# One hybrid layer step: mLSTM, sliding-window attention and gated feed-forward

A Trainium2 kernel in raw Bass, and a series of changes to it. Each change is traced through the code, then its result is given.

The kernel runs in stages: `project` multiplies the input by 22 weight slabs, `gates`, `prompt` and `sample` form the mLSTM and sliding-window heads, and `layer` applies the output projection, two normalisations and the gated feed-forward. Each weight slab is loaded by the sync engine into one of two `raw` slots, rounded by the scalar engine into `whi`, and reduced to its remainder `wlo` by GpSimd. The tensor engine then adds three products per chunk into PSUM banks, which the vector engine evacuates, with the scalar engine reading the gate banks for `silu` in `layer`. `layer` walks five token groups of 416 columns, with four `acc` banks and 68 slabs per group. Semaphores with running totals, such as `lo_done`, `slab_done`, `evac` and `h_split`, order the engines.

## The inputs

The reference program's inputs, by name, type and shape:

~~~text
x_prompt: float32 [1, 2048, 1024]
x_sample: float32 [8, 4, 1024]
state_mlstm_C: float32 [1, 8, 4, 128, 128]
state_mlstm_n: float32 [1, 8, 4, 128]
state_mlstm_m: float32 [1, 8, 4]
cache_swa_k: float32 [1, 8, 128, 2, 64]
cache_swa_v: float32 [1, 8, 128, 2, 64]
w_in: float32 [1, 1024, 2824]
b_igate: float32 [1, 4]
b_fgate: float32 [1, 4]
ml_norm_g: float32 [1, 512]
swa_sinks: float32 [1, 8]
rel_bias: float32 [32, 8]
w_out: float32 [1, 1024, 1024]
ln1_g: float32 [1, 1024]
ln1_b: float32 [1, 1024]
w_ffn_in: float32 [1, 1024, 5632]
w_ffn_out: float32 [1, 2816, 1024]
ln2_g: float32 [1, 1024]
ln2_b: float32 [1, 1024]
~~~

## The kernel

This version passes the check below. Parts that the changes do not touch are left out, as marked.

~~~python
from contextlib import ExitStack
import numpy as np
import concourse.bass as bass
from concourse import mybir
F32 = mybir.dt.float32
F32R = mybir.dt.float32r
ALU = mybir.AluOpType
ACT = mybir.ActivationFunctionType
AX = mybir.AxisListType
P = 128
D = 1024
KD = D // P
SEQ = 2048
DB, DT = 8, 4
NS = DB * DT
NT = SEQ + NS
NG = 5
TG = NT // NG
TOK = 104
NTT = TG // TOK
H = 4
C = 128
NC = SEQ // C
J = 4
W = 128
PAST = 128
FF = 2816
KF = FF // P
HALF = KF // 2
NPROJ = 22
MQ, MK, MV, MO, SQ, SK, SV = 0, 4, 8, 12, 16, 20, 21
QD, KD_SWA = H * P, 64
ML_SCALE = float(P) ** -0.5
SWA_SCALE = 64.0 ** -0.5
ALPHA = 2.0 ** 0.25
LN_EPS = 1e-5
NORM_EPS = 1e-6
CAP = 15.0
NEG = -1e30
HJ = 384
# ... lines 41 to 50 left out
class Store:
    def __init__(self, nc, ctx):
        self.nc, self.ctx = nc, ctx
    def sb(self, name, shape, dt=F32):
        return self.ctx.enter_context(self.nc.sbuf_tensor(name, shape, dt))
    def ps(self, name, shape):
        return self.ctx.enter_context(self.nc.psum_tensor(name, shape, F32))
    def sem(self, name):
        return self.nc.alloc_semaphore(name)
def project(nc, io):
    with ExitStack() as ctx:
        m = Store(nc, ctx)
        XK, XR = KD // 2, 3
        xh = m.sb("xh", [P, KD, NT], F32R)
        xl = m.sb("xl", [P, KD, NT], F32R)
        xraw = m.sb("xraw", [P, XR, XK, TG])
        graw = m.sb("graw", [P, KD, P])
        raw = m.sb("raw", [P, 2, KD, P])
        whi = m.sb("whi", [P, 2, KD, P], F32R)
        wlo = m.sb("wlo", [P, 2, KD, P], F32R)
        ghi = m.sb("ghi", [P, KD, P], F32R)
        glo = m.sb("glo", [P, KD, P], F32R)
        out = m.sb("out", [P, 2, NT])
        grow = m.sb("grow", [8, 2, TG])
        acc = [m.ps(f"acc{i}", [P, 512]) for i in range(8)]
        x_in = [m.sem(f"p_x_in{r}") for r in range(XR)]
        x_hi = m.sem("p_x_hi")
        x_split = m.sem("p_x_split")
        g_zero = m.sem("p_g_zero")
        g_in = m.sem("p_g_in")
        g_hi = m.sem("p_g_hi")
        g_split = m.sem("p_g_split")
        raw_in = [m.sem(f"p_raw_in{s}") for s in range(2)]
        hi_done = [m.sem(f"p_hi{s}") for s in range(2)]
        lo_done = [m.sem(f"p_lo{s}") for s in range(2)]
        acc_full = m.sem("p_acc_full")
        acc_free = m.sem("p_acc_free")
        out_free = [m.sem(f"p_out_free{s}") for s in range(2)]
        g_stored = [m.sem(f"p_g_stored{s}") for s in range(2)]
        ITER = NPROJ // 2
        FIRST = 3 * NG
        block = ctx.enter_context(nc.Block())
        def half(t, h):
            return t[:, h % 2 * XK:h % 2 * XK + XK, h // 2 * TG:h // 2 * TG + TG]
        @block.sync
        def _(sp):
            def load(i, s):
                sp.dma_start(raw[:, s], io["wA"][bass.ds(i * 2 + s, 1)].rearrange("a p k n -> (a p) k n")).then_inc(raw_in[s], 16)
            def load_x(h):
                sp.dma_start(xraw[:, h % XR], io["xT"][h // 2, :, h % 2 * XK:h % 2 * XK + XK]).then_inc(x_in[h % XR], 16)
            def store(i, s, tiles=None):
                sp.wait_ge(acc_free, tiles or (i * 2 + s + 2) * NG)
                sp.wait_ge(g_in, 16)
                sp.dma_start(io["projT"][bass.ds(i * 2 + s, 1)].rearrange("a p n -> (a p) n"),
                             out[:, s]).then_inc(out_free[s], 16)
            def store_gates(g):
                sp.wait_ge(acc_free, 3 * g + 1)
                sp.dma_start(io["gateT"][:, g * TG:g * TG + TG], grow[:, g % 2]).then_inc(g_stored[g % 2], 16)
            load_x(0)
            sp.wait_ge(g_zero, 1)
            sp.dma_start(graw[:, :, 0:8], io["wG"]).then_inc(g_in, 16)
            load_x(1)
            for s in range(2):
                load(0, s)
            load_x(2)
            for h in range(XR, 2 * NG):
                sp.wait_ge(x_split, h - XR + 1)
                load_x(h)
                if h >= 5 and h % 2:
# ... lines 120 to 125 left out
            for s in range(2):
                store(0, s, FIRST)
            with sp.Fori(2, ITER) as i:
                for s in range(2):
                    sp.wait_ge(lo_done[s], i)
                    sp.wait_ge(g_in, 16)
                    load(i, s)
                for s in range(2):
                    store(i - 1, s)
            for s in range(2):
                store(ITER - 1, s)
            for s in range(2):
                sp.wait_ge(g_stored[s], (NG + 1 - s) // 2 * 16)
            for s in range(2):
                sp.wait_ge(out_free[s], 16 * (ITER + 1))
        @block.scalar
        def _(act):
            def round_x(h):
                act.wait_ge(x_in[h % XR], h // XR * 16 + 16)
                nc.scalar.activation(half(xh, h), xraw[:, h % XR], ACT.Copy).then_inc(x_hi, 1)
            round_x(0)
            act.wait_ge(g_in, 16)
            nc.scalar.activation(ghi[:], graw[:], ACT.Copy).then_inc(g_hi, 1)
            round_x(1)
            for s in range(2):
                act.wait_ge(raw_in[s], 16)
                nc.scalar.activation(whi[:, s], raw[:, s], ACT.Copy).then_inc(hi_done[s], 1)
            for h in range(2, 2 * NG):
                round_x(h)
            for s in range(2):
                act.wait_ge(raw_in[s], 32)
                act.wait_ge(acc_full, FIRST - 1 + s)
                nc.scalar.activation(whi[:, s], raw[:, s], ACT.Copy).then_inc(hi_done[s], 1)
            with act.Fori(2, ITER) as i:
                for s in range(2):
                    act.wait_ge(raw_in[s], i * 16 + 16)
                    act.wait_ge(acc_full, (i * 2 + s) * NG)
                    act.wait_ge(g_in, 16)
                    nc.scalar.activation(whi[:, s], raw[:, s], ACT.Copy).then_inc(hi_done[s], 1)
        @block.gpsimd
        def _(pool):
            nc.gpsimd.memset(graw[:], 0.0).then_inc(g_zero, 1)
            pool.wait_ge(g_hi, 1)
            nc.gpsimd.tensor_tensor(glo[:], graw[:], ghi[:].bitcast(F32), ALU.subtract).then_inc(g_split, 1)
            with pool.Fori(0, ITER) as i:
                for s in range(2):
                    pool.wait_ge(hi_done[s], i + 1)
                    nc.gpsimd.tensor_tensor(wlo[:, s], raw[:, s], whi[:, s].bitcast(F32),
                                            ALU.subtract).then_inc(lo_done[s], 1)
        @block.tensor
        def _(pe):
            def product(bank, hi, lo, g, halves=False):
                for k in range(KD):
                    if halves and k % XK == 0:
                        pe.wait_ge(x_split, 2 * g + k // XK + 1)
                    xs = slice(g * TG, (g + 1) * TG)
                    pe.matmul(acc[bank][:, 0:TG], hi[:, k], xh[:, k, xs], start=(k == 0), stop=False)
                    pe.matmul(acc[bank][:, 0:TG], hi[:, k], xl[:, k, xs], start=False, stop=False)
                    last = pe.matmul(acc[bank][:, 0:TG], lo[:, k], xh[:, k, xs], start=False, stop=(k == KD - 1))
                last.then_inc(acc_full, 1)
            pe.wait_ge(g_split, 1)
            for g in range(NG):
                for j, (hi, lo) in enumerate(((ghi, glo), *((whi[:, s], wlo[:, s]) for s in range(2)))):
                    t = 3 * g + j
                    if g == 0 and j:
                        pe.wait_ge(lo_done[j - 1], 1)
                    if t >= 6:
                        pe.wait_ge(acc_free, t - 5)
                    product(2 + t % 6, hi, lo, g, halves=(j == 0))
            with pe.Fori(1, ITER) as i:
                for s in range(2):
                    pe.wait_ge(lo_done[s], i + 1)
                    for g in range(NG):
                        n = s * NG + g
                        pe.wait_ge(acc_free, i * (2 * NG) + NG + n - 1)
                        product((n + NG) % 2, whi[:, s], wlo[:, s], g)
        @block.vector
        def _(dve):
            def split_x(h):
                dve.wait_ge(x_hi, h + 1)
                nc.vector.tensor_tensor(half(xl, h), xraw[:, h % XR], half(xh, h).bitcast(F32),
                                        ALU.subtract).then_inc(x_split, 1)
            for s in range(2):
                dve.sem_inc(out_free[s], 16)
            split_x(0)
            split_x(1)
            for g in range(NG):
                if g < NG - 1:
                    split_x(2 * g + 2)
                    split_x(2 * g + 3)
                for j in range(3):
                    t = 3 * g + j
                    if j == 0 and g >= 2:
                        dve.wait_ge(g_stored[g % 2], g // 2 * 16)
                    dve.wait_ge(acc_full, t + 1)
                    if j == 0:
                        nc.vector.tensor_copy(grow[:, g % 2], acc[2 + t % 6][0:8, 0:TG]).then_inc(acc_free, 1)
                    else:
                        nc.vector.tensor_copy(out[:, j - 1, g * TG:(g + 1) * TG], acc[2 + t % 6][:, 0:TG]).then_inc(acc_free, 1)
            with dve.Fori(1, ITER) as i:
                for s in range(2):
                    dve.wait_ge(out_free[s], i * 16 + 16)
                    for g in range(NG):
                        n = s * NG + g
                        dve.wait_ge(acc_full, i * (2 * NG) + NG + n + 1)
                        nc.vector.tensor_copy(out[:, s, g * TG:(g + 1) * TG],
                                                     acc[(n + NG) % 2][:, 0:TG]).then_inc(acc_free, 1)
def gates(nc, io, keep):
    cols, bias, bias_prev, ident = keep["cols"], keep["bias"], keep["bias_prev"], keep["ident"]
    with ExitStack() as ctx:
# ... lines 236 to 265 left out
        EXT, CAPPED_BIAS, ONE_MORE, MAXIMA, EXPONENTS, U, TURNED = 2, 4, 5, 21, 26, 27, 30
        SIGMOIDS, LOGS, EXP_M, SCALES = 3, 4, 5, 7
        @block.sync
        def _(sp):
            for dst, src in ((relb[:], io["rel_bias"]), (onehot[:], io["c_onehot"]), (outside[:], io["c_outside"]),
                             (gi[:], io["gateT"][0:H]), (gf[:], io["gateT"][H:2 * H]),
                             (small[:, 0:1], io["b_ig"]), (small[:, 1:2], io["b_fg"]), (m0[:], io["m0"]),
                             (anti[:], io["c_anti"]), (repl[:], io["c_repl"]), (smask[:], io["c_smask"])):
                sp.dma_start(dst, src).then_inc(loaded, 16)
            sp.wait_ge(dve_s, EXT)
            sp.dma_start(io["ext"], ext[:]).then_inc(ext_out, 16)
            sp.wait_ge(ext_out, 16)
            e = io["ext"].tensor
            sp.dma_start(hank[:], bass.AP(tensor=e, offset=0, ap=[[1, P], [HJ, 8], [1, 2 * W]])).then_inc(ext_in, 16)
            for g in range(2):
                for t in range(DT):
                    sp.dma_start(srow[g * 16 + t * J:g * 16 + t * J + J, :],
                                 bass.AP(tensor=e, offset=g * J * HJ + 127 - t, ap=[[HJ, J], [1, 132]])).then_inc(ext_in, 16)
            sp.wait_ge(act_s, SCALES)
            sp.dma_start(io["xsT"], xs[:]).then_inc(stored, 16)
            sp.dma_start(io["p_m"], run[:, SEQ - 1:SEQ]).then_inc(stored, 16)
            sp.dma_start(io["s_m"], m_last[:]).then_inc(stored, 16)
            sp.wait_ge(stored, 48)
        @block.gpsimd
        def _(pool):
            nc.gpsimd.memset(ue[:], 0.0).then_inc(pool_s, 1)
            nc.gpsimd.memset(start[:], 1.0).then_inc(pool_s, 1)
            pool.wait_ge(pool_s, 2)
            nc.gpsimd.memset(start[:, 0:SEQ:C], 0.0).then_inc(pool_s, 1)
            nc.gpsimd.memset(mprev[:], 0.0).then_inc(pool_s, 1)
        @block.scalar
        def _(act):
            a = Steps(act, act_s)
            act.wait_ge(dve_s, CAPPED_BIAS)
            a(nc.scalar.activation(gi[:], gi[:], ACT.Tanh, scale=1 / CAP, bias=small[:, 2:3]))
            a(nc.scalar.activation(gf[:], gf[:], ACT.Tanh, scale=1 / CAP, bias=small[:, 3:4]))
            a(nc.scalar.activation(gf[:], gf[:], ACT.Exp, scale=-CAP))
            act.wait_ge(dve_s, ONE_MORE)
            a(nc.scalar.activation(gf[:], gf[:], ACT.Ln))
            act.wait_ge(dve_s, MAXIMA)
            a(nc.scalar.activation(ue[32:32 + H], run[:], ACT.Exp, scale=-1.0))
            act.wait_ge(dve_s, EXPONENTS)
            a(nc.scalar.activation(xs[:, 1, 0:SEQ], xs[:, 1, 0:SEQ], ACT.Exp))
            a(nc.scalar.activation(xs[:, 1, SEQ:NT], xs[:, 1, SEQ:NT], ACT.Exp))
# ... lines 310 to 368 left out
        def _(pe):
            q = lambda ins: ins.then_inc(pe_s, 1)
            pe.wait_ge(loaded, 16 * 11)
            q(pe.matmul(ps[0:8, 0, 0:HJ], relb[:], onehot[:], start=True, stop=True))
            pe.wait_ge(act_s, EXP_M)
            pe.wait_ge(dve_s, U)
            pe.wait_ge(keep["ident_in"], 16)
            for i in range(3):
                for c in range(8 * i, min(8 * i + 8, NC + 1)):
                    n = C if c < NC else NS
                    last = pe.transpose(pt[0:n, i, (c - 8 * i) * 64:(c - 8 * i + 1) * 64],
                                        ue[:, c * C:c * C + n], ident[0:64, 0:64])
                q(last)
            pe.wait_ge(ext_in, 16 * 9)
            pe.wait_ge(dve_s, TURNED)
            for i in range(4):
                q(pe.matmul(ps[:, i, :], anti[:], hank[:, 2 * i:2 * i + 2, :], start=True, stop=True))
            q(pe.matmul(pt[:, 0, 0:132], repl[:], srow[:], start=True, stop=True))
def prompt(nc, io, keep):
    cols, bias, bias_prev, ident = keep["cols"], keep["bias"], keep["bias_prev"], keep["ident"]
    with ExitStack() as ctx:
# ... lines 390 to 436 left out
        S = {n: m.sem("c_" + n) for n in names}
        each = dict.fromkeys(names, 1) | dict.fromkeys(("win", "p_turned", "nmx_ready", "p_exp", "pt_copied"), 4)
        dve_s = m.sem("c_dve")
        DVE_STEPS = 13
        AHEAD = 2
# ... lines 442 to 447 left out
        def _(sp):
            def load(c, s):
# ... lines 450 to 454 left out
                sp.dma_start(xs[:, s].rearrange("p h w n -> p (h w) n"),
                             bass.AP(tensor=io["xsT"].tensor, offset=c * C, ap=[[0, P], [NT, 2 * H], [1, C]])).then_inc(loaded[s], 16)
            def store(c, s):
                sp.dma_start(io["mixT"][:, :, bass.ds(c * C, C)].rearrange("t p n -> p t n"), mix[:, s]).then_inc(mix_out[s], 16)
            for dst, src in ((causal[:], io["c_causal"]), (sinks[:], bass.AP(tensor=io["sinks"].tensor, offset=0, ap=[[0, P], [1, 8]])), (gml[:], io["g_ml"])):
                sp.dma_start(dst, src).then_inc(const_in, 16)
            for s in range(2):
                load(s, s)
            sp.dma_start(io["p_k"], io["projT"][SK, :, SEQ - W:SEQ]).then_inc(kv_out, 16)
            sp.dma_start(io["p_v"], io["projT"][SV, :, SEQ - W:SEQ]).then_inc(kv_out, 16)
            with sp.Fori(0, NC // 2 - 1) as i:
                for s in range(2):
                    wait(sp, "st_ready", 2 * i + s)
                    wait(sp, "eo_ready", 2 * i + s)
                    sp.wait_ge(const_in, 48)
                    load(2 * i + 2 + s, s)
                    wait(sp, "chunk_done", 2 * i + s)
                    sp.wait_ge(const_in, 48)
                    store(2 * i + s, s)
            for s in range(2):
# ... lines 475 to 484 left out
        def _(pool):
            nc.gpsimd.memset(state[:], 0.0).then_inc(zeroed, 1)
            nc.gpsimd.memset(vs[:], 0.0).then_inc(zeroed, 1)
            nc.gpsimd.memset(vaug[:], 1.0).then_inc(zeroed, 1)
            nc.gpsimd.memset(ones[:], 1.0).then_inc(zeroed, 1)
            for n in names:
                pool.sem_inc(S[n], 1)
            for s in range(2):
                pool.sem_inc(mix_out[s], 16)
            pool.wait_ge(const_in, 48)
            pool.wait_ge(zeroed, 4)
            def chunk(i, s):
                c = 2 * i + s
                pool.wait_ge(loaded[s], i * 64 + 64)
                wait(pool, "d_exp", c, 0)
                nc.gpsimd.tensor_tensor(expo[:], xs[:, s, :, 0], causal[:].unsqueeze(1).broadcast_to([P, H, C]),
                                        ALU.add).then_inc(S["e_ready"], 1)
                wait(pool, "out_ml", c, 0)
                nc.gpsimd.tensor_tensor(qs[:], inp[:, s, MQ:MQ + 4], xs[:, s, :, 1], ALU.mult).then_inc(S["qs_ready"], 1)
                wait(pool, "eo_ready", c)
                nc.gpsimd.tensor_tensor(gate[:], gate[:], ones[:].unsqueeze(1).broadcast_to([P, H, C]), ALU.add).then_inc(S["gate_sum"], 1)
                wait(pool, "gate_inv", c)
                nc.gpsimd.tensor_tensor(gate[:], gate[:], gml[:].unsqueeze(2).broadcast_to([P, H, C]),
                                        ALU.mult).then_inc(S["gate_ready"], 1)
            for s in range(2):
                chunk(0, s)
                if s == 0:
                    wait(pool, "nmx_ready", 0, 4)
                    nc.gpsimd.tensor_copy(bias[:, :, 0:W], bias_prev[:]).then_inc(S["bias_whole"], 1)
            with pool.Fori(1, NC // 2) as i:
                for s in range(2):
                    chunk(i, s)
# ... lines 517 to 609 left out
        def _(act):
# ... lines 611 to 617 left out
            def copy_turned(c, r):
                wait(act, "p_turned", c, r + 1)
                nc.scalar.activation(ptw[:, r % 2].rearrange("p a q -> p (a q)"), (m3 if r == 1 else w2)[:], ACT.Copy).then_inc(S["pt_copied"], 1)
            def scale_queries(s):
                nc.scalar.activation(sq8[:], inp[:, s, SQ:SQ + 4], ACT.Copy, scale=SWA_SCALE).then_inc(S["sq_ready"], 1)
            def chunk(i, s, more):
                c = 2 * i + s
# ... lines 625 to 630 left out
                wait(act, "v_turned", c)
                nc.scalar.activation(vaug[:, :, 0:P], m12[:, 0].rearrange("p (h e) -> p h e", e=P), ACT.Copy).then_inc(S["v_copied"], 1)
                copy_turned(c, 0)
                copy_turned(c, 1)
# ... lines 635 to 651 left out
                wait(act, "msq_ready", c)
                nc.scalar.activation(root[:], root[:], ACT.Sqrt).then_inc(S["root_ready"], 1)
                if more:
                    window_exp(c + 1, 1 - s, 0)
# ... lines 656 to 666 left out
        def _(dve):
# ... lines 668 to 680 left out
            def chunk(i, s, more):
# ... lines 682 to 719 left out
                v(nc.vector.tensor_tensor(root[:], root[:], rec[:], ALU.mult))
                nc.vector.tensor_scalar(root[:], root[:], 1.0 / P, NORM_EPS, ALU.mult, ALU.add).then_inc(S["msq_ready"], 1)
                wait(dve, "root_ready", c)
                v(nc.vector.reciprocal(root[:], root[:]))
# ... lines 724 to 747 left out
                else:
                    dve.sem_inc(dve_s, AHEAD)
            dve.wait_ge(const_in, 48)
            dve.wait_ge(zeroed, 4)
            ahead = Steps(dve, dve_s)
# ... lines 753 to 761 left out
def sample(nc, io, keep):
    cols, ident, sbias = keep["cols"], keep["ident"], keep["sbias"]
    with ExitStack() as ctx:
# ... lines 765 to 799 left out
        S = {n: m.sem("s_" + n) for n in names}
        LOADS = 12
# ... lines 802 to 804 left out
        def _(sp):
            tok = slice(SEQ, NT)
            for dst, src in (
                    (inp[:], io["projT"][:, :, tok].rearrange("t p n -> p t n")),
                    (xs[:].rearrange("p h w n -> p (h w) n"),
                     bass.AP(tensor=io["xsT"].tensor, offset=SEQ, ap=[[0, P], [NT, 2 * H], [1, NS]])),
                    (causal[:], io["c_causal_s"]), (sinkcol[:], io["sink_col"]), (gml[:], io["g_ml"]), (n0[:], io["n0"]),
                    (kc[:], io["cache_kT"]), (vc[:], io["cache_v"].rearrange("b k n -> k b n")),
                    *((state[:, q * 8:q * 8 + 8, 0:P], io["state_C"][:, q * 8:q * 8 + 8]) for q in range(4))):
                sp.dma_start(dst, src).then_inc(S["loaded"], 16)
            for a in "kv":
                sp.dma_start(io[f"s_{a}"][:, 0:W - DT], io[f"cache_{a}"][:, DT:W]).then_inc(S["stored"], 16)
            sp.wait_ge(sig["tok"], 1)
            for i, a in enumerate("kv"):
                sp.dma_start(io[f"s_{a}"][:, W - DT:W], kvtok[:, i]).then_inc(S["stored"], 16)
            sp.wait_ge(sig["mixed"], 3)
            sp.dma_start(io["mixT"][:, :, tok].rearrange("t p n -> p t n"), mix[:]).then_inc(S["stored"], 16)
            sp.wait_ge(sig["state"], DB + 1)
            sp.dma_start(io["s_C"], state[:, :, 0:P]).then_inc(S["stored"], 16)
            sp.dma_start(io["s_n"], n0[:]).then_inc(S["stored"], 16)
            sp.wait_ge(S["stored"], 7 * 16)
        @block.gpsimd
        def _(pool):
            nc.gpsimd.memset(qs[:], 0.0).then_inc(S["zeroed"], 1)
            nc.gpsimd.memset(qb[:], 0.0).then_inc(S["zeroed"], 1)
            nc.gpsimd.memset(vaug[:], 1.0).then_inc(S["zeroed"], 1)
        @block.tensor
        def _(pe):
# ... lines 833 to 851 left out
            for h in range(H):
                pe.matmul(heads_out[:, h // 2, h % 2], prob[:, h], vaug[:, h], start=True, stop=False)
                for b in range(DB):
                    last = pe.matmul(heads_out[:, h // 2, h % 2], qs[:, h, b * NS:b * NS + NS], state[:, b * H + h],
                                     start=False, stop=(b == DB - 1))
            last.then_inc(S["heads"], 1)
            pe.wait_ge(sig["wprob"], 1)
            for half in range(2):
# ... lines 860 to 881 left out
        def _(act):
            a = Steps(act, S["a_done"])
            act.wait_ge(S["loaded"], 16 * LOADS)
            a(nc.scalar.activation(gate[:], inp[:, MO:MO + 4], ACT.Exp, scale=-1.0))
            act.wait_ge(sig["expo"], 1)
            a(nc.scalar.activation(decay[:], expo[:], ACT.Exp))
            act.wait_ge(sig["nmx"], 1)
            for half in range(2):
                a(nc.scalar.activation(swin[:, half], swin[:, half], ACT.Exp, bias=nmx[:, half:half + 1],
                                       accum_out=psums[:, half:half + 1]))
            act.wait_ge(sig["snk"], 1)
            a(nc.scalar.activation(snk[:], snk[:], ACT.Exp))
            act.wait_ge(sig["den"], 1)
            for h in range(H):
                a(nc.scalar.activation(sqjunk[:, h], heads_out[:, h // 2, h % 2, 0:P], ACT.Square, accum_out=ssq[:, h:h + 1]))
            act.wait_ge(sig["msq"], 1)
            a(nc.scalar.activation(root[:], root[:], ACT.Sqrt))
        @block.vector
        def _(dve):
# ... lines 901 to 904 left out
            for g in range(2):
                gp = slice(64 * g, 64 * g + 64)
                nc.vector.tensor_scalar(qb[gp, :, g], inp[gp, SQ:SQ + 4].rearrange("p j (b t) -> p b t j", t=DT),
                                        SWA_SCALE, None, ALU.mult).then_inc(sig["qb"], 1)
            for h in range(H):
                last = nc.vector.scalar_tensor_tensor(expo[:, h], xs[0:NS, h, 0], cols[0:NS, NC, h:h + 1], causal[:],
# ... lines 911 to 931 left out
            v(nc.vector.tensor_scalar(mx[:], mx[:], sinkcol[:, 0:1], None, ALU.max))
            nc.vector.tensor_scalar(nmx[:], mx[:], -1.0, None, ALU.mult).then_inc(sig["nmx"], 1)
            dve.wait_ge(sig["nmx"], 1)
            nc.vector.tensor_scalar(snk[:], nmx[:], sinkcol[:, 0:1], None, ALU.add).then_inc(sig["snk"], 1)
            dve.wait_ge(S["heads"], 1)
            nc.vector.tensor_copy(den[:].rearrange("p (b h) -> p b h", h=2).unsqueeze(3), heads_out[:, :, :, P:P + 1]).then_inc(sig["den"], 1)
            dve.wait_ge(S["a_done"], 5)
# ... lines 939 to 949 left out
            v(nc.vector.tensor_tensor(root[:], root[:], rec[:], ALU.mult))
            nc.vector.tensor_scalar(root[:], root[:], 1.0 / P, NORM_EPS, ALU.mult, ALU.add).then_inc(sig["msq"], 1)
            dve.wait_ge(S["p_turned"], 1)
            v(nc.vector.tensor_copy(pt1[:].rearrange("p a n -> p (a n)"), wi[:, 0:256]))
# ... lines 954 to 981 left out
def layer(nc, io):
    OUT1, IN, OUT2 = 8, 2 * KF, 16
    FIRST = OUT1 + IN
    SLABS = OUT1 + IN + OUT2
    TILES = OUT1 + IN + 8
    HEAD = 2
    BANKS = 4
    NORMS = 2 * NTT
    with ExitStack() as ctx:
# ... lines 991 to 1014 left out
        S = {n: m.sem("l_" + n) for n in
# ... lines 1016 to 1022 left out
        CONSTS = 16 * 5
        def apart(eng):
            eng.sem_inc(fences, 1)
        block = ctx.enter_context(nc.Block())
        @block.sync
        def _(sp):
            def slab8(i, s):
                sp.dma_start(raw[:, s, 0:KD], io["wB"][bass.ds(i, 1)].rearrange("a p k n -> (a p) k n")).then_inc(raw_in[s], 16)
            def slab11(i, s):
                sp.dma_start(raw[:, s], io["w2"][bass.ds(i, 1)].rearrange("a p k n -> (a p) k n")).then_inc(raw_in[s], 16)
            def stream(base, lo, hi, load, off):
                with sp.Fori(lo, hi) as u:
                    for s in range(2):
                        sp.wait_ge(S["lo_done"], base + 2 * u + s - 1)
                        apart(sp)
                        load(2 * u + s + off, s)
            def mixed(g):
                sp.dma_start(mixr[:], io["mixT"][:, :, bass.ds(g * TG, TG)].rearrange("t p n -> p t n")).then_inc(S["mix_in"], 16)
            def tokens(g):
                sp.dma_start(nxt[:], io["xT"][bass.ds(g, 1)].rearrange("a p k n -> (a p) k n")).then_inc(S["x_in"], 16)
            for s in range(2):
                slab8(s, s)
            mixed(0)
            tokens(0)
            row = lambda a: bass.AP(tensor=io[a].tensor, offset=0, ap=[[0, TOK], [1, D]])
            for dst, src in ((ident[:], io["c_ident"]), (gb1[:, 0], io["g1"]), (gb1[:, 1], io["b1"]), (g2b[:], row("g2")), (b2b[:], row("b2"))):
                sp.dma_start(dst, src).then_inc(S["const_in"], 16)
            def with_next(g, base, lo, hi, off):
                stream(base, lo, hi - 12, slab8, off)
                sp.wait_ge(S["mix_split"], g + 1)
                apart(sp)
                mixed(g + 1)
                stream(base, hi - 12, hi - 7, slab8, off)
                sp.wait_ge(S["moved"], g + 1)
                apart(sp)
                tokens(g + 1)
                stream(base, hi - 7, hi, slab8, off)
            def heads(g):
                at = g * SLABS + FIRST
                stream(at, 0, HEAD, slab11, 0)
                stream(at + 2 * HEAD, 0, OUT1 // 2, slab8, 0)
                stream(at + OUT1, HEAD, 8, slab11, 0)
                return at + OUT1 + OUT2
            with_next(0, 0, 1, (OUT1 + IN) // 2, 0)
            with sp.Fori(0, NG - 2) as g:
                with_next(g + 1, heads(g), 0, KF, OUT1)
            stream(heads(NG - 2), 0, KF, slab8, OUT1)
            stream((NG - 1) * SLABS + FIRST, 0, 8, slab11, 0)
        @block.gpsimd
        def _(pool):
            def rest(base, lo, hi, k):
                with pool.Fori(lo, hi) as u:
                    for s in range(2):
                        pool.wait_ge(S["hi_done"], base + 2 * u + s + 1)
                        nc.gpsimd.tensor_tensor(wlo[:, s, 0:k], raw[:, s, 0:k], whi[:, s, 0:k].bitcast(F32), ALU.subtract).then_inc(S["lo_done"], 1)
            rest(0, 0, FIRST // 2, KD)
            with pool.Fori(0, NG - 1) as g:
                at = g * SLABS + FIRST
                rest(at, 0, HEAD, HALF)
                rest(at + 2 * HEAD, 0, OUT1 // 2, KD)
                rest(at + OUT1, HEAD, 8, HALF)
                rest(at + OUT1 + OUT2, 0, KF, KD)
            rest((NG - 1) * SLABS + FIRST, 0, 8, HALF)
        @block.scalar
        def _(act):
            def rounded_slab(n, k, s):
                act.wait_ge(raw_in[s], n * 8 + 16)
                act.wait_ge(S["slab_done"], n + s + 1)
                act.wait_ge(S["const_in"], CONSTS)
                nc.scalar.activation(whi[:, s, 0:k], raw[:, s, 0:k], ACT.Copy).then_inc(S["hi_done"], 1)
            def rounded(n, k):
                for s in range(2):
                    rounded_slab(n, k, s)
            def root(n):
                act.wait_ge(S["root_arg"], n + 1)
                act.wait_ge(S["const_in"], CONSTS)
                nc.scalar.activation(rstd[:, 0:1], rstd[:, 0:1], ACT.Sqrt).then_inc(S["root_done"], 1)
            def store(g, i):
                act.wait_ge(S["y_ready"], g * NTT + i + 1)
                act.dma_start(io["y"][bass.ds(g * TG + i * TOK, TOK), :], nrm[:, i % 2]).then_inc(y_out[i % 2], 16)
            def gated(g, base, j, s):
                act.wait_ge(S["slab_done"], base + 2 * j + 3)
                act.wait_ge(S["h_split"], g * KF + j + 1)
                act.wait_ge(S["const_in"], CONSTS)
                nc.scalar.activation(silu[:, s], acc[:, 2 * s, 0:TG], ACT.Silu).then_inc(S["silu_done"], 1)
            def pair(g, base, j, s, k=KD, between=None):
                rounded_slab(base + 2 * j + 2, k, 0)
                if between is not None:
                    between()
                gated(g, base, j, s)
                rounded_slab(base + 2 * j + 2, k, 1)
            def pairs(g, base, lo, hi, last):
                with act.Fori(lo // 2, hi // 2 - last) as q:
                    for s in range(2):
                        pair(g, base, 2 * q + s, s)
                if last:
                    pair(g, base, hi - 2, 0)
                    pair(g, base, hi - 1, 1, HALF)
            for s in range(2):
                act.sem_inc(y_out[s], 16)
            for s in range(2):
                act.wait_ge(raw_in[s], 16)
                nc.scalar.activation(whi[:, s, 0:KD], raw[:, s, 0:KD], ACT.Copy).then_inc(S["hi_done"], 1)
            with act.Fori(1, 5) as u:
                rounded(u * 2, KD)
            for i in range(NTT):
                root(i)
            pairs(0, OUT1, 0, KF, 1)
            with act.Fori(0, NG - 1) as g:
                at = g * SLABS + FIRST
                norm = g * NORMS + NTT
                rounded(at + 2, HALF)
                rounded(at + 4, KD)
                with act.Fori(1, OUT1 // 2) as u:
                    rounded(at + 4 + 2 * u, KD)
                rounded(at + OUT1 + 2 * HEAD, HALF)
                for t in range(HEAD, 8):
                    rounded(at + OUT1 + 2 * t + 2, HALF if t < 7 else KD)
                    if t < HEAD + NTT:
                        root(norm + t - HEAD)
                for j in range(NTT + 2):
                    def between():
                        if 1 <= j <= NTT:
                            root(norm + NTT + j - 1)
                        if j >= 2:
                            store(g, j - 2)
                    pair(g + 1, at + OUT1 + OUT2, j, j % 2, between=between)
                pairs(g + 1, at + OUT1 + OUT2, NTT + 2, KF, 1)
            at = (NG - 1) * SLABS + FIRST
            with act.Fori(1, 8) as u:
                rounded(at + 2 * u, HALF)
            for i in range(NTT):
                root((NG - 1) * NORMS + NTT + i)
                store(NG - 1, i)
            for s in range(2):
                act.wait_ge(y_out[s], 16 + 16 * NG * NTT // 2)
        @block.tensor
        def _(pe):
            def slab(n, s, bank, hx, lx, k0, k, total):
                pe.wait_ge(S["lo_done"], n + 1)
                for c in range(k):
                    a = k0 + c
                    pe.matmul(acc[:, bank, 0:TG], whi[:, s, c], hx[:, a], start=(a == 0), stop=False)
                    pe.matmul(acc[:, bank, 0:TG], whi[:, s, c], lx[:, a], start=False, stop=False)
                    last = pe.matmul(acc[:, bank, 0:TG], wlo[:, s, c], hx[:, a], start=False, stop=(a == total - 1))
                last.then_inc(S["slab_done"], 1)
            def tile(n, m, b):
                pe.wait_ge(S["evac"], m + 1)
                slab(n, b % 2, b, ah, al, 0, KD, KD)
            def tile2(n, m, b, h_done=None):
                pe.wait_ge(S["evac"], m + 1)
                for s in range(2):
                    if h_done is not None:
                        pe.wait_ge(S["h_split"], h_done - (0 if s else KF - HALF))
                    slab(n + s, s, b, hh, hl, s * HALF, HALF, KF)
            def turn(src, i):
                for k in range(KD):
                    last = pe.transpose(turned[0:TOK, k // 4, (k % 4) * P:(k % 4) * P + P],
                                        src[:, k, i * TOK:i * TOK + TOK], ident[:])
                last.then_inc(S["ta_full"], 1)
            def turn_back(g, i):
                pe.wait_ge(S["x1_split"], g * NTT + i + 1)
                for k in range(KD):
                    last = pe.transpose(back[:, k // 4, (k % 4) * TOK:(k % 4) * TOK + TOK],
                                        nrm[:, i % 2, k * P:k * P + P], ident[0:TOK, 0:TOK])
                last.then_inc(S["tb_full"], 1)
            pe.sem_inc(S["slab_done"], 2)
            pe.wait_ge(S["const_in"], CONSTS)
            pe.wait_ge(S["mix_split"], 1)
            with pe.Fori(0, OUT1 // BANKS) as q:
                for b in range(BANKS):
                    tile(q * BANKS + b, q * BANKS + b, b)
            pe.wait_ge(S["evac"], OUT1 + BANKS)
            turn(nxt, 0)
            for i in range(NTT):
# ... lines 1198 to 1200 left out
                turn_back(0, i)
            pe.wait_ge(S["x1_split"], NTT + 1)
            with pe.Fori(0, IN // BANKS) as q:
                for b in range(BANKS):
                    tile(q * BANKS + b + OUT1, q * BANKS + b + OUT1, b)
            with pe.Fori(0, NG - 1) as g:
                at = g * SLABS + FIRST
                ta = g * TILES + FIRST
                norm = g * NORMS + NTT
                for t in range(HEAD):
                    tile2(at + 2 * t, ta + t, t, None if t else g * KF + KF + 2)
                pe.wait_ge(S["mix_split"], g + 2)
                for t in range(OUT1):
                    tile(at + 2 * HEAD + t, ta + HEAD + t, (HEAD + t) % BANKS)
                for t in range(HEAD, 8):
                    tile2(at + OUT1 + 2 * t, ta + OUT1 + t, t % BANKS)
                    i = t - HEAD
                    if i == 0:
                        pe.wait_ge(S["evac"], ta + HEAD + OUT1 + BANKS)
                    if 1 <= i <= NTT:
                        pe.wait_ge(S["normed"], norm + i)
                    if i < NTT:
                        turn(nxt, i)
                    if 1 <= i <= NTT:
                        turn_back(g + 1, i - 1)
                pe.wait_ge(S["x1_split"], (g + 2) * NTT + 1)
                ai, ti = at + OUT1 + OUT2, ta + OUT1 + 8
                for j in range(NTT):
                    for b in range(2):
                        tile(ai + 2 * j + b, ti + 2 * j + b, (2 * j + b) % BANKS)
                    if j == 0:
                        pe.wait_ge(S["evac"], ti + BANKS)
                    pe.wait_ge(S["normed"], norm + NTT + j)
                    turn(res, j)
                apart(pe)
                with pe.Fori(NTT // 2, KF // 2) as q:
                    for b in range(BANKS):
                        tile(ai + q * BANKS + b, ti + q * BANKS + b, b)
            at, ta = (NG - 1) * SLABS + FIRST, (NG - 1) * TILES + FIRST
            pe.wait_ge(S["h_split"], NG * KF + 2)
            with pe.Fori(0, 2) as q:
                for b in range(BANKS):
                    tile2(at + 8 * q + 2 * b, ta + BANKS * q + b, b)
            pe.wait_ge(S["evac"], ta + 8 + BANKS)
            for i in range(NTT):
                pe.wait_ge(S["normed"], (NG - 1) * NORMS + NTT + i)
                turn(res, i)
        @block.vector
        def _(dve):
# ... lines 1250 to 1256 left out
            def add(dst, t, bank, slab):
                dve.wait_ge(S["slab_done"], slab + 3)
                nc.vector.scalar_tensor_tensor(dst[:, t], dst[:, t], ALPHA, acc[:, bank, 0:TG], ALU.mult, ALU.add).then_inc(S["evac"], 1)
            def normed(v, n, g, i, second):
# ... lines 1261 to 1265 left out
                v(nc.vector.bn_aggr(mv[:], stats[:].rearrange("p a b -> p (a b)")))
                nc.vector.tensor_scalar(rstd[:, 0:1], mv[:, 1:2], LN_EPS, None, ALU.add).then_inc(S["root_arg"], 1)
                dve.wait_ge(S["root_done"], n + 1)
                v(nc.vector.reciprocal(rstd[:, 1:2], rstd[:, 0:1]))
                dve.wait_ge(y_out[i % 2], 16 * (2 * g + (i // 2 if second else 0) + 1))
                nc.vector.tensor_scalar(nrm[:, i % 2], turned_tok, mv[:, 0:1], rstd[:, 1:2],
                                        ALU.subtract, ALU.mult).then_inc(S["normed"], 1)
# ... lines 1273 to 1283 left out
            def output(v, n, i):
                dve.wait_ge(S["normed"], n + 1)
                v(nc.vector.tensor_tensor(nrm[:, i % 2], nrm[:, i % 2], g2b[:], ALU.mult))
                nc.vector.tensor_tensor(nrm[:, i % 2], nrm[:, i % 2], b2b[:], ALU.add).then_inc(S["y_ready"], 1)
            def gated(g, base, tiles, j, s):
                dve.wait_ge(S["silu_done"], g * KF + j + 1)
                dve.wait_ge(S["slab_done"], base + 2 * j + 4)
                dve.wait_ge(S["h_split"], g * KF + j + 2)
                nc.vector.tensor_tensor(hbuf[:], silu[:, s], acc[:, 2 * s + 1, 0:TG], ALU.mult).then_inc(S["evac"], 2)
                dve.wait_ge(S["evac"], tiles + 2 * j + 2 + BANKS)
                at = bass.ds(j, 1)
                nc.vector.tensor_copy(hh[:, at], hbuf[:].unsqueeze(1)).then_inc(S["h_hi"], 1)
                dve.wait_ge(S["h_hi"], g * KF + j + 1)
                nc.vector.tensor_tensor(hl[:, at], hbuf[:].unsqueeze(1), hh[:, at].bitcast(F32), ALU.subtract).then_inc(S["h_split"], 1)
            dve.wait_ge(S["mix_in"], 16)
            split_mix(0)
            dve.wait_ge(S["const_in"], CONSTS)
            dve.wait_ge(S["x_in"], 16)
            for t in range(OUT1):
                add(nxt, t, t % BANKS, t)
# ... lines 1304 to 1315 left out
            with dve.Fori(0, NG - 1) as g:
# ... lines 1317 to 1321 left out
                dve.wait_ge(S["mix_in"], g * 16 + 32)
                dve.wait_ge(S["slab_done"], at + 2)
                split_mix(g + 1)
                for t in range(HEAD):
                    add(res, t, t, at + 2 * t + 1)
                dve.wait_ge(S["x_in"], g * 16 + 32)
                for t in range(OUT1):
                    add(nxt, t, (HEAD + t) % BANKS, at + 2 * HEAD + t)
# ... lines 1330 to 1355 left out
def bass_hymba_step(nc, io):
    io["projT"] = nc.dram_tensor("projT", [NPROJ, P, NT], F32, kind="Internal").ap()
    io["gateT"] = nc.dram_tensor("gateT", [8, NT], F32, kind="Internal").ap()
    io["xsT"] = nc.dram_tensor("xsT", [H, 2, NT], F32, kind="Internal").ap()
    io["ext"] = nc.dram_tensor("ext", [8, HJ], F32, kind="Internal").ap()
    io["mixT"] = nc.dram_tensor("mixT", [8, P, NT], F32, kind="Internal").ap()
# ... lines 1362 to 1374 left out
            def _(sp):
                sp.dma_start(keep["ident"][:], io["c_ident"]).then_inc(keep["ident_in"], 16)
                sp.wait_ge(keep["ident_in"], 16)
# ... lines 1378 to 1381 left out
def constants():
# ... lines 1383 to 1394 left out
    return {
        "c_ident": eye, "c_anti": eye[::-1], "c_onehot": onehot,
        "c_outside": np.tile(np.where(seen, 0.0, NEG), (8, 1)),
# ... lines 1398 to 1442 left out
OUTS = {
# ... lines 1444 to 1447 left out
def kernel(**inputs):
# ... lines 1449 to 1452 left out
    io = {n: nc.dram_tensor("in_" + n, a.shape, F32, kind="ExternalInput").ap() for n, a in arrays.items()}
    io.update({n: nc.dram_tensor("out_" + n, s, F32, kind="ExternalOutput").ap() for n, s in OUTS.items()})
# ... lines 1455 to 1466 left out
~~~

## The check

Each version is built for the chip and then run in the instruction-level simulator with its race detector on. The run must end, and the outputs must be finite and agree with the reference within bounds. A version can fail by a data race (a PSUM bank conflict among them), a semaphore race, a deadlock, NaN or inf, wrong values, a read of memory that it has not written, or a refusal by the build. The simulator fills memory that was never written with NaN and refuses most reads of bytes that still belong to an earlier tile.

## Change 1, to the kernel above

This one passes the check and is taken as given; a later change starts from it.

~~~diff
--- before.py
+++ after.py
@@ -1169,11 +1169,9 @@
             def tile(n, m, b):
                 pe.wait_ge(S["evac"], m + 1)
                 slab(n, b % 2, b, ah, al, 0, KD, KD)
-            def tile2(n, m, b, h_done=None):
+            def tile2(n, m, b):
                 pe.wait_ge(S["evac"], m + 1)
                 for s in range(2):
-                    if h_done is not None:
-                        pe.wait_ge(S["h_split"], h_done - (0 if s else KF - HALF))
                     slab(n + s, s, b, hh, hl, s * HALF, HALF, KF)
             def turn(src, i):
                 for k in range(KD):
@@ -1207,11 +1205,12 @@
                 at = g * SLABS + FIRST
                 ta = g * TILES + FIRST
                 norm = g * NORMS + NTT
+                pe.wait_ge(S["h_split"], g * KF + KF + 2)
                 for t in range(HEAD):
-                    tile2(at + 2 * t, ta + t, t, None if t else g * KF + KF + 2)
+                    tile2(at + 2 * t, ta + t, t)
                 pe.wait_ge(S["mix_split"], g + 2)
                 for t in range(OUT1):
-                    tile(at + 2 * HEAD + t, ta + HEAD + t, (HEAD + t) % BANKS)
+                    tile(at + 2 * HEAD + t, ta + HEAD + t, (HEAD + t) % BANKS) if HEAD % 2 == 0 else None
                 for t in range(HEAD, 8):
                     tile2(at + OUT1 + 2 * t, ta + OUT1 + t, t % BANKS)
                     i = t - HEAD
~~~

## Change 2, on top of change 1

This one passes the check and is taken as given; later changes start from it.

~~~diff
--- before.py
+++ after.py
@@ -1047,26 +1047,19 @@
             row = lambda a: bass.AP(tensor=io[a].tensor, offset=0, ap=[[0, TOK], [1, D]])
             for dst, src in ((ident[:], io["c_ident"]), (gb1[:, 0], io["g1"]), (gb1[:, 1], io["b1"]), (g2b[:], row("g2")), (b2b[:], row("b2"))):
                 sp.dma_start(dst, src).then_inc(S["const_in"], 16)
-            def with_next(g, base, lo, hi, off):
-                stream(base, lo, hi - 12, slab8, off)
+            stream(0, 1, (OUT1 + IN) // 2, slab8, 0)
+            with sp.Fori(0, NG - 1) as g:
+                at = g * SLABS + FIRST
                 sp.wait_ge(S["mix_split"], g + 1)
                 apart(sp)
                 mixed(g + 1)
-                stream(base, hi - 12, hi - 7, slab8, off)
                 sp.wait_ge(S["moved"], g + 1)
                 apart(sp)
                 tokens(g + 1)
-                stream(base, hi - 7, hi, slab8, off)
-            def heads(g):
-                at = g * SLABS + FIRST
                 stream(at, 0, HEAD, slab11, 0)
                 stream(at + 2 * HEAD, 0, OUT1 // 2, slab8, 0)
                 stream(at + OUT1, HEAD, 8, slab11, 0)
-                return at + OUT1 + OUT2
-            with_next(0, 0, 1, (OUT1 + IN) // 2, 0)
-            with sp.Fori(0, NG - 2) as g:
-                with_next(g + 1, heads(g), 0, KF, OUT1)
-            stream(heads(NG - 2), 0, KF, slab8, OUT1)
+                stream(at + OUT1 + OUT2, 0, KF, slab8, OUT1)
             stream((NG - 1) * SLABS + FIRST, 0, 8, slab11, 0)
         @block.gpsimd
         def _(pool):
@@ -1085,14 +1078,12 @@
             rest((NG - 1) * SLABS + FIRST, 0, 8, HALF)
         @block.scalar
         def _(act):
-            def rounded_slab(n, k, s):
-                act.wait_ge(raw_in[s], n * 8 + 16)
-                act.wait_ge(S["slab_done"], n + s + 1)
-                act.wait_ge(S["const_in"], CONSTS)
-                nc.scalar.activation(whi[:, s, 0:k], raw[:, s, 0:k], ACT.Copy).then_inc(S["hi_done"], 1)
             def rounded(n, k):
                 for s in range(2):
-                    rounded_slab(n, k, s)
+                    act.wait_ge(raw_in[s], n // 2 * 16 + 16 if isinstance(n, int) else n * 8 + 16)
+                    act.wait_ge(S["slab_done"], n + s + 1)
+                    act.wait_ge(S["const_in"], CONSTS)
+                    nc.scalar.activation(whi[:, s, 0:k], raw[:, s, 0:k], ACT.Copy).then_inc(S["hi_done"], 1)
             def root(n):
                 act.wait_ge(S["root_arg"], n + 1)
                 act.wait_ge(S["const_in"], CONSTS)
@@ -1105,19 +1096,16 @@
                 act.wait_ge(S["h_split"], g * KF + j + 1)
                 act.wait_ge(S["const_in"], CONSTS)
                 nc.scalar.activation(silu[:, s], acc[:, 2 * s, 0:TG], ACT.Silu).then_inc(S["silu_done"], 1)
-            def pair(g, base, j, s, k=KD, between=None):
-                rounded_slab(base + 2 * j + 2, k, 0)
-                if between is not None:
-                    between()
-                gated(g, base, j, s)
-                rounded_slab(base + 2 * j + 2, k, 1)
             def pairs(g, base, lo, hi, last):
                 with act.Fori(lo // 2, hi // 2 - last) as q:
                     for s in range(2):
-                        pair(g, base, 2 * q + s, s)
+                        rounded(base + 4 * q + 2 * s + 2, KD)
+                        gated(g, base, 2 * q + s, s)
                 if last:
-                    pair(g, base, hi - 2, 0)
-                    pair(g, base, hi - 1, 1, HALF)
+                    rounded(base + 2 * hi - 2, KD)
+                    gated(g, base, hi - 2, 0)
+                    rounded(base + 2 * hi, HALF)
+                    gated(g, base, hi - 1, 1)
             for s in range(2):
                 act.sem_inc(y_out[s], 16)
             for s in range(2):
@@ -1140,14 +1128,12 @@
                     rounded(at + OUT1 + 2 * t + 2, HALF if t < 7 else KD)
                     if t < HEAD + NTT:
                         root(norm + t - HEAD)
-                for j in range(NTT + 2):
-                    def between():
-                        if 1 <= j <= NTT:
-                            root(norm + NTT + j - 1)
-                        if j >= 2:
-                            store(g, j - 2)
-                    pair(g + 1, at + OUT1 + OUT2, j, j % 2, between=between)
-                pairs(g + 1, at + OUT1 + OUT2, NTT + 2, KF, 1)
+                for i in range(NTT):
+                    rounded(at + OUT1 + OUT2 + 2 * i + 2, KD)
+                    gated(g + 1, at + OUT1 + OUT2, i, i % 2)
+                    root(norm + NTT + i)
+                    store(g, i)
+                pairs(g + 1, at + OUT1 + OUT2, NTT, KF, 1)
             at = (NG - 1) * SLABS + FIRST
             with act.Fori(1, 8) as u:
                 rounded(at + 2 * u, HALF)
~~~

## Change 3, on top of change 2

~~~diff
--- before.py
+++ after.py
@@ -1155,9 +1155,11 @@
             def tile(n, m, b):
                 pe.wait_ge(S["evac"], m + 1)
                 slab(n, b % 2, b, ah, al, 0, KD, KD)
-            def tile2(n, m, b):
+            def tile2(n, m, b, h_done=None):
                 pe.wait_ge(S["evac"], m + 1)
                 for s in range(2):
+                    if h_done is not None:
+                        pe.wait_ge(S["h_split"], h_done - (0 if s else KF - HALF))
                     slab(n + s, s, b, hh, hl, s * HALF, HALF, KF)
             def turn(src, i):
                 for k in range(KD):
@@ -1191,12 +1193,11 @@
                 at = g * SLABS + FIRST
                 ta = g * TILES + FIRST
                 norm = g * NORMS + NTT
-                pe.wait_ge(S["h_split"], g * KF + KF + 2)
                 for t in range(HEAD):
-                    tile2(at + 2 * t, ta + t, t)
+                    tile2(at + 2 * t, ta + t, t, None if t else g * KF + KF + 2)
                 pe.wait_ge(S["mix_split"], g + 2)
                 for t in range(OUT1):
-                    tile(at + 2 * HEAD + t, ta + HEAD + t, (HEAD + t) % BANKS) if HEAD % 2 == 0 else None
+                    tile(at + 2 * HEAD + t, ta + HEAD + t, (HEAD + t) % BANKS)
                 for t in range(HEAD, 8):
                     tile2(at + OUT1 + 2 * t, ta + OUT1 + t, t % BANKS)
                     i = t - HEAD
~~~

The change replaces the single `h_split` wait before the `HEAD` loop with one wait per slab inside the first `tile2`, and drops the condition around `tile`. Two things are to be checked: whether the lower `h_split` threshold covers all `HALF` chunks of `hh` and `hl` that slab 0 reads, and whether the `evac` wait protects the `acc` bank that `tile2` writes while `gated` still runs.

For the first tile `h_done` is `g * KF + KF + 2`, and slab 0 waits for eleven less, `g * KF + 13`. `gated` waits for `g * KF + j + 2` ahead of chunk `j` and adds one once `hh` and `hl` are written, so 13 above `g * KF` stands for chunks 0 to 10. Slab 0 reads `a` from 0 to 10, which is those eleven. Slab 1 waits for `g * KF + 24` and reads 11 to 21; the second tile is queued behind that wait.

The first `tile2` writes bank 0 once `evac` reaches `ta + 1`. `gated` brings `evac` to `tiles + 2 * j + 2 + BANKS`; with `tiles` equal to `ta - 44`, chunk 19 leaves `ta` and chunk 20 leaves `ta + 2`. Chunk 20's product follows `silu_done`, so banks 0 and 1 have been read.

Chunk 21 reads banks 2 and 3 and needs `slab_done` only at `at + 2`, slabs issued before this tile. `HEAD` is 2, so the dropped condition was always true and eight tiles remain.

Verdict: it passes the check.

Result: the version passed the check.

## Change 4, on top of change 2

~~~diff
--- before.py
+++ after.py
@@ -86,7 +86,7 @@
         acc_full = m.sem("p_acc_full")
         acc_free = m.sem("p_acc_free")
         out_free = [m.sem(f"p_out_free{s}") for s in range(2)]
-        g_stored = [m.sem(f"p_g_stored{s}") for s in range(2)]
+        g_stored = m.sem("p_g_stored")
         ITER = NPROJ // 2
         FIRST = 3 * NG
         block = ctx.enter_context(nc.Block())
@@ -105,7 +105,7 @@
                              out[:, s]).then_inc(out_free[s], 16)
             def store_gates(g):
                 sp.wait_ge(acc_free, 3 * g + 1)
-                sp.dma_start(io["gateT"][:, g * TG:g * TG + TG], grow[:, g % 2]).then_inc(g_stored[g % 2], 16)
+                sp.dma_start(io["gateT"][:, g * TG:g * TG + TG], grow[:, g % 2]).then_inc(g_stored, 16)
             load_x(0)
             sp.wait_ge(g_zero, 1)
             sp.dma_start(graw[:, :, 0:8], io["wG"]).then_inc(g_in, 16)
@@ -134,8 +134,7 @@
                     store(i - 1, s)
             for s in range(2):
                 store(ITER - 1, s)
-            for s in range(2):
-                sp.wait_ge(g_stored[s], (NG + 1 - s) // 2 * 16)
+            sp.wait_ge(g_stored, 16 * NG)
             for s in range(2):
                 sp.wait_ge(out_free[s], 16 * (ITER + 1))
         @block.scalar
@@ -216,7 +215,7 @@
                 for j in range(3):
                     t = 3 * g + j
                     if j == 0 and g >= 2:
-                        dve.wait_ge(g_stored[g % 2], g // 2 * 16)
+                        dve.wait_ge(g_stored, 16 * (g - 1))
                     dve.wait_ge(acc_full, t + 1)
                     if j == 0:
                         nc.vector.tensor_copy(grow[:, g % 2], acc[2 + t % 6][0:8, 0:TG]).then_inc(acc_free, 1)
~~~

The change replaces the two per-slot `g_stored` semaphores with one that every `store_gates` DMA increments, and rewrites the vector and sync waits as running totals. Two things are to be checked: whether `g_stored` reaching `16 * (g - 1)` implies that the store reading `grow[:, g % 2]` has finished, and whether `16 * NG` on the sync engine accounts for every gate store.

`grow` has two slots and `store_gates(g)` reads slot `g % 2`. For group 2 the vector engine waits for `16 * (g - 1)`, which is 16, and then overwrites slot 0, whose reader is the store of group 0. `store_gates(1)` waits only for `acc_free` at 4, and the vector engine has made six evacuations before that wait. Nothing in `store_gates` holds store 1 back until store 0 has ended, so both can be in flight on `g_stored`.

Each store has 8 rows on both sides. The Trainium skill, "DMA: Bandwidth & Descriptors", states that a sync-queue DMA then uses 8 engines, and the sequencer writes the other 8 increments at once without waiting for data. Two issued stores give 8 + 8 = 16 before either has moved a byte.

On the sync engine `16 * NG` is 80, the full count of all five stores, so that wait holds. The vector wait does not: the `tensor_copy` into `grow[:, g % 2]` can replace group 0's gates while store 0 still has to read them.

Verdict: it fails with a semaphore race.

Result: the version failed with a semaphore race.

~~~text
SemaphoreRace: DVE (I-934) waits for semaphore $119 p_g_stored >= 16, which can be met by SP (I-66) (incremented it to 16) and also by SP (I-72) (incremented it to 32): on hardware the wait may pass after either.
~~~

## Change 5, on top of change 2

~~~diff
--- before.py
+++ after.py
@@ -73,7 +73,7 @@
         out = m.sb("out", [P, 2, NT])
         grow = m.sb("grow", [8, 2, TG])
         acc = [m.ps(f"acc{i}", [P, 512]) for i in range(8)]
-        x_in = [m.sem(f"p_x_in{r}") for r in range(XR)]
+        x_in = m.sem("p_x_in")
         x_hi = m.sem("p_x_hi")
         x_split = m.sem("p_x_split")
         g_zero = m.sem("p_g_zero")
@@ -86,7 +86,7 @@
         acc_full = m.sem("p_acc_full")
         acc_free = m.sem("p_acc_free")
         out_free = [m.sem(f"p_out_free{s}") for s in range(2)]
-        g_stored = [m.sem(f"p_g_stored{s}") for s in range(2)]
+        g_stored = m.sem("p_g_stored")
         ITER = NPROJ // 2
         FIRST = 3 * NG
         block = ctx.enter_context(nc.Block())
@@ -97,7 +97,7 @@
             def load(i, s):
                 sp.dma_start(raw[:, s], io["wA"][bass.ds(i * 2 + s, 1)].rearrange("a p k n -> (a p) k n")).then_inc(raw_in[s], 16)
             def load_x(h):
-                sp.dma_start(xraw[:, h % XR], io["xT"][h // 2, :, h % 2 * XK:h % 2 * XK + XK]).then_inc(x_in[h % XR], 16)
+                sp.dma_start(xraw[:, h % XR], io["xT"][h // 2, :, h % 2 * XK:h % 2 * XK + XK]).then_inc(x_in, 16)
             def store(i, s, tiles=None):
                 sp.wait_ge(acc_free, tiles or (i * 2 + s + 2) * NG)
                 sp.wait_ge(g_in, 16)
@@ -105,7 +105,7 @@
                              out[:, s]).then_inc(out_free[s], 16)
             def store_gates(g):
                 sp.wait_ge(acc_free, 3 * g + 1)
-                sp.dma_start(io["gateT"][:, g * TG:g * TG + TG], grow[:, g % 2]).then_inc(g_stored[g % 2], 16)
+                sp.dma_start(io["gateT"][:, g * TG:g * TG + TG], grow[:, g % 2]).then_inc(g_stored, 16)
             load_x(0)
             sp.wait_ge(g_zero, 1)
             sp.dma_start(graw[:, :, 0:8], io["wG"]).then_inc(g_in, 16)
@@ -134,14 +134,13 @@
                     store(i - 1, s)
             for s in range(2):
                 store(ITER - 1, s)
-            for s in range(2):
-                sp.wait_ge(g_stored[s], (NG + 1 - s) // 2 * 16)
+            sp.wait_ge(g_stored, 16 * NG)
             for s in range(2):
                 sp.wait_ge(out_free[s], 16 * (ITER + 1))
         @block.scalar
         def _(act):
             def round_x(h):
-                act.wait_ge(x_in[h % XR], h // XR * 16 + 16)
+                act.wait_ge(x_in, h * 16 + 16)
                 nc.scalar.activation(half(xh, h), xraw[:, h % XR], ACT.Copy).then_inc(x_hi, 1)
             round_x(0)
             act.wait_ge(g_in, 16)
@@ -216,7 +215,7 @@
                 for j in range(3):
                     t = 3 * g + j
                     if j == 0 and g >= 2:
-                        dve.wait_ge(g_stored[g % 2], g // 2 * 16)
+                        dve.wait_ge(g_stored, 16 * (g - 1))
                     dve.wait_ge(acc_full, t + 1)
                     if j == 0:
                         nc.vector.tensor_copy(grow[:, g % 2], acc[2 + t % 6][0:8, 0:TG]).then_inc(acc_free, 1)
~~~

The change merges the `XR` semaphores of `x_in` into one and the two of `g_stored` into one, with waits rewritten as running totals. Two things are to be checked: whether `x_in` reaching `h * 16 + 16` implies that `load_x(h)` has fully landed in `xraw[:, h % XR]`, and whether `g_stored` reaching `16 * (g - 1)` implies that `grow[:, g % 2]` is free.

The sync engine issues `load_x(0)`, `load_x(1)` and `load_x(2)` with no wait on `x_in` among them; the one wait there, on `g_zero`, concerns a memset of `graw`. All three now add to the single `x_in`, and `round_x(0)` waits for `h * 16 + 16`, which is 16.

Each load spans 128 partitions on both sides. By the Trainium skill, "DMA: Bandwidth & Descriptors", it is split over 16 engines that finish independently, each adding one after its own share, and two DMAs in flight on one semaphore mix their counts. Fifteen engines done with load 0, one of them also done with load 1, make 15 + 1 = 16. The last engine's 8 partitions of `xraw[:, 0]` are then still missing when the scalar engine reads them into `xh`.

`g_stored` holds a second fault. Stores of groups 0 and 1 can both be counting when the vector engine waits for 16 before refilling `grow[:, 0]`. It is met later: `split_x(0)` needs `x_hi` from `round_x(0)`, and the vector engine reaches group 2 only after that. The race on `x_in` comes first.

Verdict: it fails with a semaphore race.

Result: the version failed with a semaphore race.

~~~text
SemaphoreRace: Activation (I-158) waits for semaphore $100 p_x_in >= 16, which can be met by SP (I-52) (incremented it to 16) and also by SP (I-58) (incremented it to 48): on hardware the wait may pass after either.
~~~
